# A change to a kernel

A Trainium2 kernel in raw Bass. Each change is traced through the code before it is run; then its result is given, and at the end why.

## The inputs

From the reference program:

~~~python
D_MODEL = 1024
BATCH = 1
SEQ = 1024
DEPTH = 1
PLE_DIM = 256
N_HEADS = 16
N_KV_HEADS = 2
HEAD_DIM = 64
GROUP = N_HEADS // N_KV_HEADS
ATTN_WIDTH = N_HEADS * HEAD_DIM
KV_WIDTH = N_KV_HEADS * HEAD_DIM
CONV_WIDTH = D_MODEL
CONV_KERNEL = 31
WINDOW = 128
BLOCK = 128
ROPE_DIM = HEAD_DIM // 4
ROPE_THETA = 500000.0
N_BRANCH = 2
EPS = 1e-6
MAX_POS_OFFSET = 1024
COL_SIZES = (CONV_WIDTH, CONV_WIDTH, CONV_WIDTH,
             ATTN_WIDTH, KV_WIDTH, KV_WIDTH, ATTN_WIDTH,
             D_MODEL, D_MODEL)
IN_WIDTH = sum(COL_SIZES)
kernel_name = "hybrid_conformer_conv_swa_sink_gated_merge"
_drawn_inputs = setup_inputs
def setup_inputs(seed: int = 0) -> dict:
    key = jax.random.key(seed)
    ks = jax.random.split(key, 20)
    f32 = jnp.float32
    x = jax.random.normal(ks[0], (BATCH, SEQ, D_MODEL), f32)
    p = jax.random.normal(ks[1], (DEPTH, BATCH, SEQ, PLE_DIM), f32)
    offsets = jax.random.randint(ks[2], (BATCH, 1), 0, MAX_POS_OFFSET, dtype=jnp.int32)
    positions = offsets + jnp.arange(SEQ, dtype=jnp.int32)[None, :]
    w_in = jax.random.normal(ks[3], (DEPTH, D_MODEL, IN_WIDTH), f32) * D_MODEL ** -0.5
    ln_pre = 1.0 + 0.05 * jax.random.normal(ks[4], (DEPTH, D_MODEL), f32)
    ln_post = 1.0 + 0.05 * jax.random.normal(ks[5], (DEPTH, D_MODEL), f32)
    w_dw = jax.random.normal(ks[6], (DEPTH, CONV_KERNEL, CONV_WIDTH), f32) * CONV_KERNEL ** -0.5
    b_dw = 0.02 * jax.random.normal(ks[7], (DEPTH, CONV_WIDTH), f32)
    conv_ln_g = 1.0 + 0.05 * jax.random.normal(ks[8], (DEPTH, CONV_WIDTH), f32)
    conv_ln_b = 0.02 * jax.random.normal(ks[9], (DEPTH, CONV_WIDTH), f32)
    w_pw = jax.random.normal(ks[10], (DEPTH, CONV_WIDTH, CONV_WIDTH), f32) * CONV_WIDTH ** -0.5
    sinks = 0.5 * jax.random.normal(ks[11], (DEPTH, N_HEADS), f32)
    w_br_conv = jax.random.normal(ks[12], (DEPTH, CONV_WIDTH, D_MODEL), f32) * CONV_WIDTH ** -0.5
    w_br_attn = jax.random.normal(ks[13], (DEPTH, ATTN_WIDTH, D_MODEL), f32) * ATTN_WIDTH ** -0.5
    w_out = jax.random.normal(ks[14], (DEPTH, D_MODEL, D_MODEL), f32) * D_MODEL ** -0.5
    w_ple_gate = jax.random.normal(ks[15], (DEPTH, D_MODEL, D_MODEL), f32) * D_MODEL ** -0.5
    w_ple_proj = jax.random.normal(ks[16], (DEPTH, PLE_DIM, D_MODEL), f32) * PLE_DIM ** -0.5
    return {"x": x, "p": p, "positions": positions, "w_in": w_in, "ln_pre": ln_pre,
            "ln_post": ln_post, "w_dw": w_dw, "b_dw": b_dw, "conv_ln_g": conv_ln_g,
            "conv_ln_b": conv_ln_b, "w_pw": w_pw, "sinks": sinks, "w_br_conv": w_br_conv,
            "w_br_attn": w_br_attn, "w_out": w_out, "w_ple_gate": w_ple_gate,
            "w_ple_proj": w_ple_proj}
def setup_inputs(seed=0):
    import zlib
    import numpy as np
    out = dict(_drawn_inputs(seed))
    spreads = {}
    factors = {'conv_ln_b': 4.323, 'sinks': 8.0}
    for name, (base, spread) in spreads.items():
        noise = np.random.default_rng([zlib.crc32(name.encode()), seed]).standard_normal(out[name].shape)
        drawn = base * np.exp(spread * noise) if base else spread * noise
        out[name] = __import__('jax').numpy.asarray(drawn.astype(out[name].dtype))
    for name, factor in factors.items():
        out[name] = (out[name] * factor).astype(out[name].dtype)
    return out
~~~

## The kernel

This version passes the check below. Parts that the changes do not touch are left out, as marked.

~~~python
from contextlib import ExitStack
import concourse.bass as bass
from concourse import mybir
F32 = mybir.dt.float32
F32R = mybir.dt.float32r
I32 = mybir.dt.int32
U32 = mybir.dt.uint32
ALU = mybir.AluOpType
ACT = mybir.ActivationFunctionType
AX_X = mybir.AxisListType.X
P = 128
D = 1024
S = 1024
KT = D // P
HALF = 512
# ... lines 16 to 19 left out
NB = S // P
HD = 64
SUB = 32
# ... lines 23 to 33 left out
D0 = 50
# ... lines 35 to 49 left out
NCOL = COL_SGN + 1
def build(nc, dram):
    with ExitStack() as ctx:
        def sem(name):
            return ctx.enter_context(nc.semaphore(name))
        KB = 1024
        start = (nc.sbuf_base + 31) // 32 * 32
        RA, RB, RC, RD, RE = (start + 32 * KB * j for j in range(5))
        W = start + 160 * KB
        G = W + 24 * KB
        def at(name, shape, dt, offset):
            return nc.alloc_sbuf_tensor_at(name, [P] + shape, dt, offset=offset)
        h_hi = at("h_hi", [KT, S], F32R, RA)
        h_lo = at("h_lo", [KT, S], F32R, RB)
# ... lines 64 to 79 left out
        rtmp = at("rtmp", [S], F32, RE + 20 * KB)
        v_t = at("v_t", [S], F32, RE + 24 * KB)
        k_raw = at("k_raw", [S], F32, RE + 28 * KB)
        probs = [at(f"probs{g}", [HEADS // 2, P], F32, RE + KB * (24, 28)[g]) for g in range(2)]
        packs = [at(f"pack{n}", [S], F32, RE + 24 * KB) for n in range(2)]
        pt_all = at("pt_all", [2, HEADS // 2, HD], F32, G + 12 * KB)
        pt_prev = at("pt_prev", [HEADS // 2, HD], F32, RE + 20 * KB)
        gate_val = at("gate_val", [HALF], F32, RE + 22 * KB)
        vstep = at("vstep", [NB - 1, P], F32, RE + 12 * KB)
        o_hi = at("o_hi", [KT, S], F32R, RE)
# ... lines 90 to 93 left out
        y_hi = at("y_hi", [KT, S], F32R, RE)
# ... lines 95 to 98 left out
        x1_hi = at("x1_hi", [KT, S], F32R, RE)
        x1_lo = at("x1_lo", [KT, S], F32R, RD)
        result = at("result", [KT, S], F32, RA)
        ple_all = at("ple_all", [KT, S], F32, RB)
        w_raw = at("w_raw", [2, KT * P], F32, W)
# ... lines 104 to 118 stand in the diff
        small = G + 22 * KB + 4 * ((NCOL + 7) // 8 * 8)
        names = {}
        for name, n in (("half_g", KT), ("half_b", KT), ("mean_sq", 8), ("rstd", 8), ("expo", 8), ("sq_sums", 8), ("sinks", 16),
                        ("smax", 16), ("nmax", 16), ("esink", 16), ("denom", 16), ("rden", 16)):
            names[name] = at(name, [n], F32, small)
            small += 4 * n
# ... lines 125 to 130 stand in the diff
        psb = ctx.enter_context(nc.psum_tensor("psb", [P, 4, HALF], F32))
        consts_loaded = sem("consts_loaded")
# ... lines 133 to 152 left out
        vec = sem("vec")
        pool_own = sem("pool_own")
        sq_made = sem("sq_made")
        trig_ready = sem("trig_ready")
        init_done = sem("init_done")
        p_hi_ready = sem("p_hi_ready")
        p_lo_ready = sem("p_lo_ready")
        ang_ready = sem("ang_ready")
        sin_ready = sem("sin_ready")
        rows_squared = sem("rows_squared")
# ... lines 163 to 167 left out
        diag_ready = sem("diag_ready")
        bcast_done = sem("bcast_done")
# ... lines 170 to 173 left out
        csum_done = sem("csum_done")
        x_again = [sem(f"x_again{n}") for n in range(4)]
        ple_loaded = sem("ple_loaded")
        vstep_ready = sem("vstep_ready")
        half_done = sem("half_done")
# ... lines 179 to 184 stand in the diff
        last_roped = sem("last_roped")
        rope_done = sem("rope_done")
# ... lines 187 to 230 left out
        class Chain:
            def __init__(self, eng, s):
                self.eng, self.s, self.base, self.n = eng, s, 0, 0
            def step(self, ins):
                ins.then_inc(self.s, 1)
                self.n += 1
            def wait(self):
                self.eng.wait_ge(self.s, self.base + self.n)
# ... lines 239 to 260 left out
        def _(sp):
            def load_weights(step, slot, need=None):
                if need is not None:
                    sp.wait_ge(w_lo_ready, need)
                sp.dma_start(w_raw[:, slot, :], WALL[:, step, :]).then_inc(w_loaded[slot], 16)
# ... lines 266 to 339 left out
            def store(h, m):
                sp.wait_ge(out_ready[h], m + 1)
                sp.dma_start(OUT[:, m, h * HALF:(h + 1) * HALF],
                             result[:, m, h * HALF:(h + 1) * HALF]).then_inc(stored, 16)
# ... lines 344 to 349 left out
        def _(pe):
            def product(slot, rhs_hi, rhs_lo, ready=None, kts=KT, wslot=0, wk=0, halves=(0, 1), beside=None):
                for k in range(kts):
                    if beside is not None:
                        beside(k)
                    if ready is not None:
                        pe.wait_ge(lo_ready, ready + k + 1)
                    passes = ((w_hi, rhs_hi), (w_lo, rhs_hi), (w_hi, rhs_lo))
                    for n, (w, r) in enumerate(passes):
                        for h in halves:
                            mm = nc.tensor.matmul(psg[:, slot, h * HALF:(h + 1) * HALF],
# ... lines 361 to 363 left out
                mm.then_inc(tile_done, 1)
            def first_pair():
                order = [(slot, k) for k in range(KT - 3) for slot in range(2)]
                order += [(slot, k) for slot in range(2) for k in range(KT - 3, KT)]
                for slot, k in order:
# ... lines 369 to 373 left out
                    for n, (w, r) in enumerate(((w_hi, h_hi), (w_lo, h_hi), (w_hi, h_lo))):
                        if slot == 0 and n == 2:
                            pe.wait_ge(lo_ready, k + 1)
                        for h in range(2):
                            mm = nc.tensor.matmul(psg[:, slot, h * HALF:(h + 1) * HALF], w[:, slot, k * P:(k + 1) * P],
                                                  r[:, k, h * HALF:(h + 1) * HALF],
                                                  start=(k == 0 and n == 0), stop=(k == KT - 1 and n == 2))
                    if k == KT - 1:
                        mm.then_inc(tile_done, 1)
            def tile(a2, j, rhs_hi, rhs_lo, ready=None, halves=(0, 1), beside=None):
                pe.wait_ge(w_lo_ready, a2 * 2 + (j + PLE_STEPS + 1))
                pe.wait_ge(ps_free[j], a2 + 4)
                product(j, rhs_hi, rhs_lo, ready, wslot=j, halves=halves, beside=beside)
            def pairs(first, last, rhs_hi, rhs_lo, ready=None, halves=(0, 1)):
                with pe.Fori(first // 2, last // 2) as i:
                    tile(i, 0, rhs_hi, rhs_lo, ready, halves)
                    tile(i, 1, rhs_hi, rhs_lo, None, halves)
            def late_pair(first, rhs_hi, rhs_lo, ready, half):
                cols_h = slice(half * HALF, (half + 1) * HALF)
                order = [(0, k) for k in range(KT - 1)] + [(1, 0), (1, 1), (1, 2), (0, KT - 1)]
                order += [(1, k) for k in range(3, KT)]
                for slot, k in order:
                    if k == 0:
                        pe.wait_ge(w_lo_ready, first + slot + PLE_STEPS + 1)
                        pe.wait_ge(ps_free[slot], first // 2 + 4)
                    if slot == 0:
                        pe.wait_ge(lo_ready, ready + k + 1)
                    for n, (w, r) in enumerate(((w_hi, rhs_hi), (w_lo, rhs_hi), (w_hi, rhs_lo))):
                        mm = nc.tensor.matmul(psg[:, slot, cols_h], w[:, slot, k * P:(k + 1) * P], r[:, k, cols_h],
                                              start=(k == 0 and n == 0), stop=(k == KT - 1 and n == 2))
                    if k == KT - 1:
                        mm.then_inc(tile_done, 1)
            def norm_pair(first, rhs_hi, rhs_lo, ready, half, h):
                blocks = (range(NB // 2), range(NB // 2, NB))[h]
                def sum_squares(k):
                    if k == 4:
# ... lines 410 to 416 stand in the diff
                pe.wait_ge(ready, count)
                for c in blocks:
# ... lines 419 to 429 stand in the diff
                cols_k = slice((k * 4 + t % 4) * P, (k * 4 + t % 4 + 1) * P)
                w, r = ((wp_hi, p_hi), (wp_lo, p_hi), (wp_hi, p_lo))[n]
                out = psb[:, 2 + h, :] if slot is None else psg[:, slot, h * HALF:(h + 1) * HALF]
                mm = nc.tensor.matmul(out, w[:, t // 4, cols_k], r[:, k, h * HALF:(h + 1) * HALF],
                                      start=(k == 0 and n == 0), stop=(k == PLE_KT - 1 and n == 2))
                if (k, n, h) == (PLE_KT - 1, 2, 1):
                    mm.then_inc(tile_done, 1)
            def ple_step(t, k):
                for n in range(3):
                    for h in range(2):
                        ple_pass(t, k, n, h)
            def ple_tile(t):
                for k in range(PLE_KT):
                    ple_step(t, k)
            pe.wait_ge(init_done, 1)
            for n in range(WARM_UP):
                nc.tensor.matmul(psb[:, 0, 0:P], ones[:], ones[:], start=True, stop=True)
            for k, h in ((0, 0), (0, 1), (1, 0)):
                pe.wait_ge((w_first_hi, w_hi_ready)[k], 1)
                pe.wait_ge(p_hi_ready, 2 * k + h + 1)
                for t in range(3):
# ... lines 451 to 466 left out
            pe.wait_ge(ple_free, 1)
# ... lines 468 to 475 stand in the diff
            first_pair()
            pairs(A0 + 2, Q0, h_hi, h_lo)
            def turn_values(k):
# ... lines 479 to 481 left out
                for c in range(NB):
                    mm = nc.tensor.transpose(psb[:, 2 + c // 4, (c % 4) * P:(c % 4 + 1) * P], v_t[:, c * P:(c + 1) * P], ident[:])
                mm.then_inc(v_turned, 1)
            tile(Q0 // 2, 0, h_hi, h_lo)
            tile(Q0 // 2, 1, h_hi, h_lo, beside=turn_values)
            pairs(Q0 + 2, C0, h_hi, h_lo)
            def scores(p, jp):
# ... lines 489 to 508 left out
                for j2 in range(2):
                    for sub in range(1 if n == 0 else P // SUB):
                        for par in range(2):
# ... lines 512 to 514 left out
                            first, width = (P, P) if n == 0 else (sub * SUB, P + SUB)
                            keys = n * P - P + first
                            mm = nc.tensor.matmul(psb[out_rows, 2 * jp + par, j2 * 2 * P + first:j2 * 2 * P + first + width],
                                                  qo[rows, 4 * g + 2 * jp + j2, queries],
                                                  kdup[rows, g, keys:keys + width], start=True, stop=True)
                mm.then_inc(scores_done, 1)
            def turn(p):
# ... lines 522 to 527 left out
                for jp in range(2):
                    for h in range(4):
                        for side in range(2):
                            queries = slice(side * HD, side * HD + HD)
                            bank, first = turn_place(p, side, jp)
                            mm = nc.tensor.transpose(psg_banks[:, bank, first + h * HD:first + h * HD + HD],
                                                     probs[g][queries, 4 * jp + h, :], ident[queries, queries])
                mm.then_inc(turned, 1)
# ... lines 536 to 545 left out
            def outputs(p):
# ... lines 547 to 561 left out
                for side in range(2):
                    for par in range(2):
                        mm = nc.tensor.matmul(out_of(p, side, par), vmix[:, n, gs], heads_of(pt_all[:, side], par),
                                              start=(n == 0), stop=True)
                mm.then_inc(pv_done, 1)
            def attention(p):
# ... lines 568 to 582 left out
                for k in range(KT):
                    if (p, k) in ((1, 6), (2, 5)):
                        turn(p - 1)
                    for m, (w, r) in enumerate(((w_hi, h_hi), (w_lo, h_hi), (w_hi, h_lo))):
                        mm = nc.tensor.matmul(gate_bank(p), w[:, t % 2, k * P:(k + 1) * P], r[:, k, half],
                                              start=(k == 0 and m == 0), stop=(k == KT - 1 and m == 2))
                mm.then_inc((half_done, tile_done)[h], 1)
# ... lines 590 to 596 left out
                elif k == 5:
                    outputs(LAST_P)
# ... lines 599 to 607 stand in the diff
            pe.wait_ge(o_ready, LAST_P - 1)
            tile(D0 // 2, 0, h_hi, h_lo, beside=attention_end)
            pe.wait_ge(o_ready, 2 * NB)
# ... lines 611 to 617 stand in the diff
            late_pair(H0, m_hi, m_lo, 4 * KT, 0)
            pairs(H0 + 2, H0 + KT, m_hi, m_lo, None, (0,))
# ... lines 620 to 623 left out
            pairs(I0 + 2, I1, x1_hi, x1_lo, None, (0,))
            pairs(I1, TILES, x1_hi, x1_lo, 6 * KT, (1,))
        @block.gpsimd
        def _(pool):
            own = Chain(pool, pool_own)
            nc.gpsimd.memset(ones[:], 1.0).then_inc(init_done, 1)
            own.step(nc.gpsimd.memset(expo[:], -0.5))
            pool.wait_ge(init_done, 1)
            own.wait()
            own.step(nc.gpsimd.tensor_tensor(rstd[:], ones[:, 0:NB], expo[:], ALU.pow))
            nc.gpsimd.memset(sums[:], 0.0).then_inc(csum_done, 1)
            def rsqrt(n, c=slice(0, NB)):
                pool.wait_ge(msq_ready, n)
                own.wait()
                nc.gpsimd.tensor_tensor(rstd[:, c], mean_sq[:, c], expo[:, c], ALU.pow).then_inc(rstd_ready, 1)
# ... lines 639 to 641 left out
            own.step(nc.gpsimd.tensor_tensor(cos_t[:], v_t[:], v_t[:], ALU.mult))
            own.wait()
            nc.gpsimd.tensor_scalar(cos_t[:], cos_t[:], -2.0, 1.0, ALU.mult, ALU.add).then_inc(trig_ready, 1)
            nc.gpsimd.tensor_scalar(sin_t[:], sin_t[:], cols[:, COL_SGN:COL_SGN + 1], None, ALU.mult).then_inc(trig_ready, 1)
            pool.wait_ge(mean_done, 1)
            nc.gpsimd.memset(sums[:], 0.0).then_inc(var_summed, 1)
# ... lines 648 to 651 left out
        def _(act):
            def settled():
                act.nop(nofuse=True)
            def high(a2, j):
                act.wait_ge(w_loaded[j % 2], (a2 + j // 2) * 16 + 16)
                act.wait_ge(tile_done, a2 * 2 + (j + KT - 1))
                nc.scalar.activation(w_hi[:, j % 2, :], w_raw[:, j % 2, :], ACT.Copy).then_inc(w_hi_ready, 1)
# ... lines 659 to 662 left out
            def split_high(dst, k, src, scale=1.0):
                settled()
                nc.scalar.activation(dst[:, k, :], src, ACT.Copy, scale=scale).then_inc(hi_ready, 1)
# ... lines 666 to 668 left out
            nc.scalar.activation(wp_hi[:, 0, 0:FIRST], wp_raw[:, 0, 0:FIRST], ACT.Copy).then_inc(w_first_hi, 1)
            for n, (k, part) in enumerate(P_PARTS):
                if n == 2:
                    act.wait_ge(wp_loaded[0], 16)
                    nc.scalar.activation(wp_hi[:, 0, FIRST:], wp_raw[:, 0, FIRST:], ACT.Copy).then_inc(w_hi_ready, 1)
                act.wait_ge(p_loaded[min(n, 2)], 16)
                nc.scalar.activation(p_hi[:, k, part], p_raw[:, k, part], ACT.Copy).then_inc(p_hi_ready, 1)
            def read_ple(t):
# ... lines 677 to 679 left out
                nc.scalar.activation(ple_out[:, t, :], src, ACT.Copy).then_inc(ple_freed(t), PLE_FREES[t])
# ... lines 681 to 684 left out
            def first_high(j):
                act.wait_ge(w_loaded[j], 16)
                nc.scalar.activation(w_hi[:, j, :], w_raw[:, j, :], ACT.Copy).then_inc(w_hi_ready, 1)
# ... lines 688 to 693 left out
            nc.scalar.activation(wp_hi[:, 1, :], wp_raw[:, 1, :], ACT.Copy).then_inc(w_hi_ready, 1)
# ... lines 695 to 738 left out
            def query_pair(i, conv_over=False):
                for j in range(2):
# ... lines 741 to 745 left out
                    nc.scalar.activation(qo[:, i * 2 + j, :], psg[:, j, :], ACT.Copy).then_inc(ps_free[j], 1)
# ... lines 747 to 750 left out
            nc.scalar.activation(vmix[upper_half], turned_values[upper_half], ACT.Copy).then_inc(v_ready, 1)
            nc.scalar.activation(vmix[lower_half, 1:], turned_values[lower_half, 0:NB - 1], ACT.Copy).then_inc(v_ready, 1)
            nc.scalar.activation(vmix[lower_half, 0, :], turned_values[lower_half, 0, :], ACT.Copy).then_inc(v_ready, 1)
            query_pair(1)
            query_pair(2, True)
            nc.scalar.activation(v_last[lower_half], turned_values[lower_half, NB - 1, :], ACT.Copy).then_inc(v_ready, 1)
            query_pair(KT // 2 - 1)
            def copy_turned(p):
                act.wait_ge(turned, p + 1)
                act.wait_ge(pv_done, p)
                if p == LAST_P:
                    for side in range(2):
                        nc.scalar.activation(pt_all[:, side].rearrange("p h q -> p (h q)"), psg_banks[:, 2 + side, :],
                                             ACT.Copy).then_inc(pt_copied, 1)
                    return
                nc.scalar.activation(pt_all[:, 0].rearrange("p h q -> p (h q)"), psg_banks[:, whole_bank(p), :],
                                     ACT.Copy).then_inc(pt_copied, 1)
                nc.scalar.activation(pt_all[:, 1].rearrange("p (jp h) q -> p jp (h q)", jp=2),
                                     psg_banks[:, bank_pair(p), 0:QUARTER], ACT.Copy).then_inc(pt_copied, 1)
# ... lines 770 to 783 left out
            def copy_outputs(p):
# ... lines 785 to 788 left out
                nc.scalar.activation(qo[:, 4 * g:4 * g + 4, n * P:(n + 1) * P].rearrange("p m (b q) -> p b m q", b=2),
                                     psg_banks[:, bank_pair(p + 1), QUARTER:HALF].rearrange("p b (m q) -> p b m q", m=4), ACT.Copy).then_inc(o_ready, 1)
            def gate_half(p):
# ... lines 792 to 802 left out
                nc.scalar.activation(gate_val[:], gate_bank(p), ACT.Copy).then_inc((half_free, ps_free[n % 2])[h], 1)
# ... lines 804 to 810 left out
            for p in range(2 * NB):
# ... lines 812 to 819 left out
                if p > 0:
                    copy_turned(p - 1)
# ... lines 822 to 827 stand in the diff
            copy_turned(2 * NB - 1)
            spill_gate(NB - 1)
# ... lines 830 to 837 left out
            for m in range(KT):
                a2, j = (D0 + m) // 2, m % 2
# ... lines 840 to 855 left out
                nc.scalar.activation((tanh_t, work)[k % 2][:], conv[:, k, :], ACT.Tanh, bias=half_b[:, k:k + 1],
                                     scale=half_g[:, k:k + 1]).then_inc(ln_tanh, 1)
# ... lines 858 to 864 stand in the diff
                if m == 0:
                    act.wait_ge(tile_done, E0 + KT)
# ... lines 867 to 889 left out
            def x_back(h, k):
                act.dma_start(x_ring[:, k % 4, :], XT[:, k, h * HALF:(h + 1) * HALF]).then_inc(x_again[k % 4], 16)
# ... lines 892 to 901 left out
            def x1_high(h, k):
                half = slice(h * HALF, (h + 1) * HALF)
                act.wait_ge(full_ready, (3 + h) * KT + k + 1)
                nc.scalar.activation(x1_hi[:, k, half], wout[:, k, half], ACT.Copy).then_inc(hi_ready, 1)
# ... lines 906 to 933 left out
        def _(dve):
# ... lines 935 to 938 left out
            def low(step, slot):
                dve.wait_ge(w_hi_ready, step + 1)
                nc.vector.tensor_tensor(w_lo[:, slot, :], w_raw[:, slot, :], w_hi[:, slot, :].bitcast(F32),
                                        ALU.subtract).then_inc(w_lo_ready, 1)
            def tile_low(t):
                low(t + PLE_STEPS, t % 2)
            def split_low(dst, hi, k, src, count, scale=1.0):
                dve.wait_ge(hi_ready, count)
                stt(dst[:, k, :], src, scale, hi[:, k, :].bitcast(F32), ALU.mult, ALU.subtract).then_inc(lo_ready, 1)
            def variance(n, c=slice(0, NB)):
                dve.wait_ge(msq_done, n - 2)
                nc.vector.tensor_scalar(mean_sq[:, c], psb[:, 2, c], 1.0 / D, EPS, ALU.mult, ALU.add).then_inc(msq_ready, 1)
# ... lines 951 to 962 stand in the diff
            for n, (k, part) in enumerate(P_PARTS):
                if n == 2:
                    dve.wait_ge(w_hi_ready, 1)
                    nc.vector.tensor_tensor(wp_lo[:, 0, FIRST:], wp_raw[:, 0, FIRST:], wp_hi[:, 0, FIRST:].bitcast(F32),
                                            ALU.subtract).then_inc(w_lo_ready, 1)
                dve.wait_ge(p_hi_ready, n + 1)
                nc.vector.tensor_tensor(p_lo[:, k, part], p_raw[:, k, part], p_hi[:, k, part].bitcast(F32),
                                        ALU.subtract).then_inc(p_lo_ready, 1)
            def read_ple(t):
                slot = ple_slot(t)
                src = psb[:, 2:4, :].rearrange("p b s -> p (b s)") if slot is None else psg[:, slot, :]
# ... lines 974 to 978 left out
            nc.vector.tensor_tensor(wp_lo[:, 1, :], wp_raw[:, 1, :], wp_hi[:, 1, :].bitcast(F32),
                                    ALU.subtract).then_inc(w_lo_ready, 1)
            read_ple(2)
            first, second = slice(0, NB // 2), slice(NB // 2, NB)
            variance_of_rows(first)
            read_ple(3)
            dve.wait_ge(ident_loaded, 16)
            diagonal(1, first)
            read_ple(4)
            variance_of_rows(second)
            diagonal(2, second, at=NB // 2)
# ... lines 990 to 996 stand in the diff
                    stt(conv[:, k, :], conv[:, k, :], col("ln_pre", k), banks01, ALU.mult, ALU.mult).then_inc(full_ready, 1)
                if k > 0:
                    dve.wait_ge(ple_spilled[k - 1], 16)
                    split_low(h_lo, h_hi, k - 1, conv[:, k - 1, :], k)
            taps = cols[:, COL_TAPS:COL_TAPS + KT * TAPS]
            own.step(nc.vector.tensor_scalar(taps, taps, 0.5, None, ALU.mult))
            own.step(nc.vector.tensor_scalar(half_g[:], cols[:, COL["ln_g"]:COL["ln_g"] + KT], 0.5, None, ALU.mult))
            own.step(nc.vector.tensor_scalar(half_b[:], cols[:, COL["ln_b"]:COL["ln_b"] + KT], 0.5, None, ALU.mult))
            dve.wait_ge(tile_done, KT)
            dve.wait_ge(pos_loaded, 16)
            own.step(nc.vector.tensor_copy(v_t[:], k_raw[:].bitcast(I32)))
            own.wait()
            own.step(nc.vector.tensor_scalar(cos_t[:], v_t[:], cols[:, COL_INV:COL_INV + 1], None, ALU.mult))
            own.wait()
            own.step(nc.vector.tensor_scalar(sin_t[:], cos_t[:], 0.15915494309189535, MAGIC, ALU.mult, ALU.add))
            own.wait()
            own.step(nc.vector.tensor_scalar(sin_t[:], sin_t[:], MAGIC, None, ALU.subtract))
            tile_low(2)
            for part in TWO_PI:
                own.wait()
                own.step(stt(cos_t[:], sin_t[:], -part, cos_t[:], ALU.mult, ALU.add))
            own.wait()
# ... lines 1019 to 1022 left out
            def conv_input(i):
# ... lines 1024 to 1027 left out
                stt(u[i % 2][:, PAD:], tanh_t[:], 1.0, psg[:, 1, :], ALU.add, ALU.mult).then_inc(ps_free[1], 1)
            def add_to_mean(i):
                dve.wait_ge(conv_done, i + 2)
                dve.wait_ge(csum_done, i + 1)
                nc.vector.tensor_tensor(sums[:], sums[:], conv[:, i, :], ALU.add).then_inc(csum_done, 1)
            def conv_steps():
                for i in range(KT):
# ... lines 1035 to 1051 left out
                    own.wait()
# ... lines 1053 to 1065 left out
            def rope(n, rows, columns, loaded):
# ... lines 1067 to 1071 left out
                own.wait()
                own.step(nc.vector.tensor_tensor(rotated, rotated, sin_t[0:rows, columns], ALU.mult))
                own.step(nc.vector.tensor_tensor(t, t, cos_t[0:rows, columns], ALU.mult))
                own.wait()
# ... lines 1076 to 1104 left out
            def maxima(p, jp):
# ... lines 1106 to 1109 left out
                if n == 0:
                    four_scores = probs[g][:, 4 * jp:4 * jp + 4, :]
                    stt(four_scores, heads(upper_q[:], 4), NEG, score_banks(jp)[:, :, P:], ALU.mult, ALU.add).then_inc(prev_used, 1)
# ... lines 1113 to 1118 left out
            def with_sinks(p):
                g8 = slice(8 * (p % 2), 8 * (p % 2) + 8)
                own.wait()
                own.step(stt(smax[:, g8], smax[:, g8], SCALE, sinks[:, g8], ALU.mult, ALU.max))
                own.wait()
                own.step(nc.vector.tensor_scalar(nmax[:, g8], smax[:, g8], -1.0, None, ALU.mult))
                own.wait()
                nc.vector.tensor_tensor(esink[:, g8], sinks[:, g8], smax[:, g8], ALU.subtract).then_inc(max_ready, 1)
            def normalise(p):
# ... lines 1128 to 1131 left out
                own.wait()
                own.step(nc.vector.reciprocal(rden[:, g8], denom[:, g8]))
                own.wait()
                for jp in range(2):
                    hs = four(g, jp)
                    four_probs = probs[g][:, 4 * jp:4 * jp + 4, :]
                    nc.vector.tensor_tensor(four_probs, four_probs,
                                            rden[:, hs].rearrange("p (h a) -> p h a", a=1).to_broadcast([P, 4, P]),
                                            ALU.mult).then_inc(probs_ready, 1)
            def mask_turned(p, side):
# ... lines 1142 to 1146 left out
                nc.vector.tensor_tensor(pt_prev[rows], pt_all[rows, side],
                                        mixed[rows, rows].rearrange("p (a q) -> p a q", a=1).to_broadcast([HD, HEADS // 2, HD]),
                                        ALU.mult).then_inc(pt_masked, 1)
            def gate_half(p):
# ... lines 1151 to 1158 left out
                stt(ring[:, n % 2, half], tanh_t[:, half], 1.0, gate_val[:], ALU.add, ALU.mult).then_inc(gated, 1)
# ... lines 1160 to 1163 left out
            def value_steps():
                dve.wait_ge(v_ready, 4)
                upper_half, lower_half = slice(0, HD), slice(HD, P)
                nc.vector.tensor_tensor(vstep[upper_half], vmix[upper_half, 0:NB - 1, :], vmix[upper_half, 1:NB, :],
                                        ALU.subtract).then_inc(vstep_ready, 1)
                nc.vector.tensor_tensor(vstep[lower_half, 0:NB - 2, :], vmix[lower_half, 2:NB, :], vmix[lower_half, 1:NB - 1, :],
                                        ALU.subtract).then_inc(vstep_ready, 1)
                nc.vector.tensor_tensor(vstep[lower_half, NB - 2, :], v_last[lower_half], vmix[lower_half, NB - 1, :],
                                        ALU.subtract).then_inc(vstep_ready, 1)
            for p in range(2 * NB):
# ... lines 1174 to 1183 left out
                    rope_in_place(KT - 1, LAST_PARTS[2], 3, rtmp[:, 0:2 * P], rtmp[:, 2 * P:4 * P])
                if p == 2:
# ... lines 1186 to 1191 stand in the diff
                    mask_turned(p - 1, 1)
                normalise(p)
# ... lines 1194 to 1197 left out
            def centre(c):
                dve.wait_ge(mean_done, 1)
                stt(conv[:, c, :], banks01, -1.0 / D, conv[:, c, :], ALU.mult, ALU.add).then_inc(centred, 1)
            def add_to_variance(c):
                dve.wait_ge(sq_made, c + 1)
                dve.wait_ge(var_summed, c + 1)
                nc.vector.tensor_tensor(sums[:], sums[:], ring[:, c % 2, :], ALU.add).then_inc(var_summed, 1)
            own.wait()
            for m in range(KT):
# ... lines 1207 to 1213 stand in the diff
                dve.wait_ge(ps_free[j], a2 + 5)
                nc.vector.tensor_tensor(qo[:, m, :], qo[:, m, :], work[:], ALU.mult).then_inc(full_ready, 1)
# ... lines 1216 to 1218 left out
                split_low(o_lo, o_hi, m, qo[:, m, :], m + (KT + 1), 0.5)
                if m < KT // 2:
# ... lines 1221 to 1227 stand in the diff
                own.step(nc.vector.tensor_scalar(conv[:, k, :], conv[:, k, :], col("ln_g", k), col("ln_b", k), ALU.mult, ALU.add))
                own.wait()
                stt(conv[:, k, :], (tanh_t, work)[k % 2][:], 1.0, conv[:, k, :], ALU.add, ALU.mult).then_inc(ln_full, 1)
# ... lines 1231 to 1235 left out
            for m in range(KT):
# ... lines 1237 to 1247 left out
                stt(merged[:, m, :], ring[:, j, :], 1.0, psg[:, j, :], ALU.add, ALU.mult).then_inc(ps_free[j], 1)
                tile_low(E0 + m + 2)
            c_low(KT - 1)
            with dve.Fori(0, KT // 2) as i:
                for j in range(2):
# ... lines 1253 to 1255 left out
                    nc.vector.tensor_tensor(work[:], psg[:, j, :], ring[:, j, :], ALU.mult).then_inc(ps_free[j], 1)
                    low(i * 2 + (j + F0 + 2 + PLE_STEPS), j)
                    split_low(y_lo, y_hi, m, work[:], m + (3 * KT + 1), 0.5)
            with dve.Fori(0, KT // 2) as i:
                for j in range(2):
# ... lines 1261 to 1263 left out
                    stt(work[:], ring[:, j, :], 1.0, psg[:, j, :], ALU.add, ALU.mult).then_inc(ps_free[j], 1)
# ... lines 1265 to 1268 left out
            own.step(nc.vector.memset(sums[:], 0.0))
            own.wait()
            def add_square(a2, j, m, h):
                half = slice(h * HALF, (h + 1) * HALF)
                dve.wait_ge(ps_free[j], a2 + 5)
                dve.wait_ge(sq_used, m + h * KT)
# ... lines 1275 to 1281 stand in the diff
                nc.vector.tensor_tensor(wout[:, k, half], wout[:, k, half], x_ring[:, k % 4, :], ALU.add).then_inc(full_ready, 1)
            def x1_low(h, k):
                half = slice(h * HALF, (h + 1) * HALF)
                dve.wait_ge(hi_ready, (5 + h) * KT + k + 1)
                nc.vector.tensor_tensor(x1_lo[:, k, half], wout[:, k, half], x1_hi[:, k, half].bitcast(F32),
                                        ALU.subtract).then_inc(lo_ready, 1)
# ... lines 1288 to 1292 left out
            def gate_tiles(h, ms):
                half = slice(h * HALF, (h + 1) * HALF)
                for m in ms:
                    dve.wait_ge(ps_free[m % 2], (I0 + h * KT + m) // 2 + 5)
                    own.step(stt(result[:, m, half], result[:, m, half], 1.0, ple_all[:, m, half], ALU.add, ALU.mult))
                own.wait()
                for m in ms:
                    stt(result[:, m, half], result[:, m, half], 0.5, wout[:, m, half], ALU.mult, ALU.add).then_inc(out_ready[h], 1)
            with dve.Fori(0, KT // 2) as i:
                for j in range(2):
                    add_square(i + H0 // 2, j, i * 2 + j, 0)
                    low(i * 2 + (j + H0 + 2 + PLE_STEPS), j)
# ... lines 1305 to 1318 stand in the diff
            for m in range(KT):
                if m < KT - 2:
# ... lines 1321 to 1326 left out
def kernel(x, p, positions, w_in, ln_pre, ln_post, w_dw, b_dw, conv_ln_g, conv_ln_b,
# ... lines 1328 to 1336 left out
    first = np.stack([glu, val, gconv, gattn], axis=2).reshape(P, 4 * KT, KT * P)
    ple = k_major(np.asarray(w_ple_proj)[0]).reshape(P, PLE_STEPS, 4, PLE_KT, P).transpose(0, 1, 3, 2, 4).reshape(P, PLE_STEPS, KT * P)
    weights = np.concatenate([ple, first, k, v, q, cgate, agate] +
# ... lines 1340 to 1347 left out
    part, free = np.arange(P)[:, None], np.arange(P)[None, :]
# ... lines 1349 to 1368 left out
~~~

## The check

Each version is built for the chip and then run in the instruction-level simulator with its race detector on. The run must end, and the outputs must be finite and agree with the reference within bounds. A version can fail by a data race, a semaphore race, a deadlock, NaN or inf, wrong values, a read of memory that it has not written, or a refusal by the build. The simulator fills memory that was never written with NaN and refuses most reads of bytes that still belong to an earlier tile. The race detector takes semaphore waits and drains, with what follows from them, as order. Queue order serves between TensorE's matmuls and transposes, except in the row-tile case below; on another engine it does not order a compute instruction's write after an earlier compute instruction's read, whatever the distance. It also counts as data races, when nothing orders them, two engines on one PSUM bank and 32-partition quadrant, reads included; two matmuls from different row tiles of one tiling mode into one bank and quadrant; and two Pool instructions in which different Q7 cores both read or both write the same 16 partitions, the cores being counted from each operand's start partition. A wait on an engine's compute instruction covers its earlier compute instructions. Most reads of SBUF or PSUM bytes last written under another tensor's name are refused, padding included.

## Change 1, to the kernel above

~~~diff
--- before.py
+++ after.py
@@ -104,15 +104,20 @@
         w_hi = at("w_hi", [2, KT * P], F32R, W + 8 * KB)
         w_lo = at("w_lo", [2, KT * P], F32R, W + 16 * KB)
         tanh_t = at("tanh_t", [S], F32, G)
-        diag = at("diag", [NB, P], F32, G)
-        diag_ln = at("diag_ln", [NB, P], F32, G + 4 * KB)
+        diag_hi = at("diag_hi", [NB, P], F32R, G)
+        diag_lo = at("diag_lo", [NB, P], F32R, G + 4 * KB)
+        diag_ln_hi = at("diag_ln_hi", [NB, P], F32R, G + 4 * KB)
+        diag_ln_lo = at("diag_ln_lo", [NB, P], F32R, G + 8 * KB)
         x_ring = at("x_ring", [4, HALF], F32, G + 4 * KB)
         ring = at("ring", [2, S], F32, G + 4 * KB)
         work = at("work", [S], F32, G + 12 * KB)
         square = at("square", [HALF], F32, G + 14 * KB)
         sums = at("sums", [S], F32, G + 16 * KB)
+        sums_lo = at("sums_lo", [S], F32R, G + 16 * KB)
+        sums_hi = at("sums_hi", [S], F32R, RE + 16 * KB)
         ident = at("ident", [P], F32, G + 20 * KB)
         ones = at("ones", [P], F32, G + 20 * KB + 512)
+        ones_r = at("ones_r", [P], F32R, G + 20 * KB + 512)
         mixed = at("mixed", [P], F32, G + 21 * KB)
         upper_q = at("upper_q", [P], F32, G + 21 * KB + 512)
         cols = at("cols", [NCOL], F32, G + 22 * KB)
@@ -125,6 +130,9 @@
         half_g, half_b, mean_sq, rstd, expo, sq_sums = (names[n] for n in (
             "half_g", "half_b", "mean_sq", "rstd", "expo", "sq_sums"))
         sinks, smax, nmax, esink, denom, rden = (names[n] for n in ("sinks", "smax", "nmax", "esink", "denom", "rden"))
+        rstd_hi = at("rstd_hi", [NB], F32R, small)
+        rstd_lo = at("rstd_lo", [NB], F32, small + 4 * NB)
+        small += 8 * NB
         v_last = cols[:, COL_TAPS:COL_TAPS + P]
         assert small <= nc.sbuf_usable_end
         psg = ctx.enter_context(nc.psum_tensor("psg", [P, 2, S], F32))
@@ -179,6 +187,9 @@
         half_free = sem("half_free")
         gated = sem("gated")
         mean_done = sem("mean_done")
+        sums_hi_ready = sem("sums_hi_ready")
+        sums_lo_ready = sem("sums_lo_ready")
+        diag_lo_ready = sem("diag_lo_ready")
         centred = sem("centred")
         packed = [sem(f"packed{n}") for n in range(2)]
         unpacked = [sem(f"unpacked{n}") for n in range(2)]
@@ -410,7 +421,7 @@
                         mean_square(sq_used, (h + 1) * KT, blocks)
                 def roots(k):
                     if k == 1:
-                        broadcast(h + 4, (h,))
+                        broadcast(h + 4, (h,), diag_hi, diag_hi[:, NB // 2:])
                 tile(first // 2, 0, rhs_hi, rhs_lo, ready, (half,), sum_squares)
                 tile(first // 2, 1, rhs_hi, rhs_lo, None, (half,), roots)
             def mean_square(ready, count, blocks=range(NB), bank=2):
@@ -419,11 +430,13 @@
                     mm = nc.tensor.matmul(psb[:, bank, c:c + 1], sums[:, c * P:(c + 1) * P], ones[:, 0:1],
                                           start=True, stop=True)
                 mm.then_inc(msq_done, 1)
-            def broadcast(n, banks=(0, 1), source=diag, first=0):
-                pe.wait_ge(diag_ready, n)
-                dg = source[:].rearrange("p c q -> p (c q)")
-                for h, bank in enumerate(banks, first):
-                    mm = nc.tensor.matmul(psb[:, bank, :], ones[:], dg[:, h * HALF:(h + 1) * HALF], start=True, stop=True)
+            def broadcast(n, banks=(0, 1), hi=diag_hi, lo=diag_lo):
+                for part, (source, ready) in enumerate(((hi, diag_ready), (lo, diag_lo_ready))):
+                    pe.wait_ge(ready, n)
+                    dg = source[:].rearrange("p c q -> p (c q)")
+                    for h, bank in enumerate(banks):
+                        mm = nc.tensor.matmul(psb[:, bank, :], ones_r[:], dg[:, h * HALF:(h + 1) * HALF],
+                                              start=(part == 0), stop=(part == 1))
                 mm.then_inc(bcast_done, 1)
             def ple_pass(t, k, n, h):
                 slot = ple_slot(t)
@@ -468,8 +481,7 @@
             ple_tile(5)
             pe.wait_ge(ps_free[1], 2)
             ple_step(6, 0)
-            broadcast(1, (0,))
-            broadcast(2, (1,), first=1)
+            broadcast(2)
             ple_step(6, 1)
             pe.wait_ge(ple_free, 2)
             ple_tile(7)
@@ -599,9 +611,12 @@
             def conv_mean(k):
                 if k != 1:
                     return
-                pe.wait_ge(csum_done, KT + 1)
-                for h in range(2):
-                    mm = nc.tensor.matmul(psb[:, h, :], ones[:], sums[:, h * HALF:(h + 1) * HALF], start=True, stop=True)
+                pe.wait_ge(sums_hi_ready, 1)
+                pe.wait_ge(sums_lo_ready, 1)
+                for part, source in enumerate((sums_hi, sums_lo)):
+                    for h in range(2):
+                        mm = nc.tensor.matmul(psb[:, h, :], ones_r[:], source[:, h * HALF:(h + 1) * HALF],
+                                              start=(part == 0), stop=(part == 1))
                 mm.then_inc(mean_done, 1)
             pe.wait_ge(half_free, NB)
             pe.wait_ge(pt_copied, 2 * LAST_P)
@@ -611,7 +626,7 @@
             tile(D0 // 2, 1, h_hi, h_lo, beside=conv_mean)
             pairs(D0 + 2, D0 + 6, h_hi, h_lo)
             tile(D0 // 2 + 3, 0, h_hi, h_lo, beside=lambda k: mean_square(var_summed, KT + 1) if k == 1 else None)
-            tile(D0 // 2 + 3, 1, h_hi, h_lo, beside=lambda k: broadcast(3, source=diag_ln) if k == 1 else None)
+            tile(D0 // 2 + 3, 1, h_hi, h_lo, beside=lambda k: broadcast(3, hi=diag_ln_hi, lo=diag_ln_lo) if k == 1 else None)
             pairs(E0, F0, o_hi, o_lo, KT)
             pairs(F0, G0, c_hi, c_lo, 2 * KT)
             pairs(G0, H0, y_hi, y_lo, 3 * KT)
@@ -822,6 +837,9 @@
                 exps(p)
                 if p > 0 and p % 2 == 0:
                     spill_gate(p // 2 - 1)
+                if p == 12:
+                    act.wait_ge(csum_done, KT + 1)
+                    nc.scalar.activation(sums_hi[:], sums[:], ACT.Copy).then_inc(sums_hi_ready, 1)
             gate_half(2 * NB - 1)
             next_high(2 * NB - 1)
             copy_outputs(2 * NB - 2)
@@ -858,7 +876,7 @@
             def c_high(k):
                 act.wait_ge(ln_full, k + 1)
                 split_high(c_hi, k, conv[:, k, :], 0.5)
-            act.wait_ge(bcast_done, 3)
+            act.wait_ge(bcast_done, 2)
             for m in range(KT):
                 a2, j = (E0 + m) // 2, m % 2
                 load_gate(m, j, a2)
@@ -951,12 +969,19 @@
             def variance_of_rows(c):
                 dve.wait_ge(rows_squared, c.stop)
                 nc.vector.tensor_scalar(mean_sq[:, c], sq_sums[:, c], 1.0 / D, EPS, ALU.mult, ALU.add).then_inc(msq_ready, 1)
-            def diagonal(n, c=slice(0, NB), into=diag, at=0):
+            def diagonal(n, c=slice(0, NB), hi=diag_hi, lo=diag_lo, at=0):
                 k = c.stop - c.start
                 dve.wait_ge(rstd_ready, n)
-                nc.vector.tensor_tensor(into[:, at:at + k, :], ident[:].rearrange("p (a q) -> p a q", a=1).to_broadcast([P, k, P]),
-                                        rstd[:, c].rearrange("p (c a) -> p c a", a=1).to_broadcast([P, k, P]),
-                                        ALU.mult).then_inc(diag_ready, 1)
+                def scaled(into, factors, ready):
+                    nc.vector.tensor_tensor(into[:, at:at + k, :], ident[:].rearrange("p (a q) -> p a q", a=1).to_broadcast([P, k, P]),
+                                            factors[:, c].rearrange("p (c a) -> p c a", a=1).to_broadcast([P, k, P]),
+                                            ALU.mult).then_inc(ready, 1)
+                own.step(nc.vector.tensor_copy(rstd_hi[:, c], rstd[:, c]))
+                scaled(hi, rstd, diag_ready)
+                own.wait()
+                own.step(nc.vector.tensor_tensor(rstd_lo[:, c], rstd[:, c], rstd_hi[:, c].bitcast(F32), ALU.subtract))
+                own.wait()
+                scaled(lo, rstd_lo, diag_lo_ready)
             dve.wait_ge(w_first_hi, 1)
             nc.vector.tensor_tensor(wp_lo[:, 0, 0:FIRST], wp_raw[:, 0, 0:FIRST], wp_hi[:, 0, 0:FIRST].bitcast(F32),
                                     ALU.subtract).then_inc(w_first_lo, 1)
@@ -990,7 +1015,7 @@
             tile_low(0)
             tile_low(1)
             dve.wait_ge(consts_loaded, 16)
-            dve.wait_ge(bcast_done, 2)
+            dve.wait_ge(bcast_done, 1)
             for k in range(KT + 1):
                 if k < KT:
                     dve.wait_ge(x_loaded[k], 16)
@@ -1186,6 +1211,9 @@
                     rope_in_place(KT - 1, LAST_PARTS[3], 4, rtmp[:, 0:2 * P], rtmp[:, 2 * P:4 * P])
                 if p == 3:
                     value_steps()
+                if p == 14:
+                    dve.wait_ge(sums_hi_ready, 1)
+                    nc.vector.tensor_tensor(sums_lo[:], sums[:], sums_hi[:].bitcast(F32), ALU.subtract).then_inc(sums_lo_ready, 1)
                 if p > 0:
                     mask_turned(p - 1, 0)
                     next_low(p - 1)
@@ -1207,7 +1235,7 @@
                 a2, j = (D0 + m) // 2, m % 2
                 if m == 6:
                     variance(3)
-                    diagonal(3, into=diag_ln)
+                    diagonal(3, hi=diag_ln_hi, lo=diag_ln_lo)
                 dve.wait_ge(tanh_ready, m + (2 * KT + 1))
                 stt(work[:], tanh_t[:], 1.0, psg[:, j, :], ALU.add, ALU.mult).then_inc(ps_free[j], 1)
                 tile_low(D0 + m + 2)
@@ -1221,7 +1249,7 @@
                     add_to_variance(2 * m)
                     add_to_variance(2 * m + 1)
             def norm_scale(k):
-                dve.wait_ge(bcast_done, 3)
+                dve.wait_ge(bcast_done, 2)
                 nc.vector.tensor_tensor(conv[:, k, :], conv[:, k, :], banks01, ALU.mult).then_inc(ln_scaled, 1)
             def norm_finish(k):
                 dve.wait_ge(ln_tanh, k + 1)
@@ -1275,7 +1303,7 @@
                 nc.vector.tensor_tensor(sums[:, half], sums[:, half], square[:], ALU.add).then_inc(sq_used, 1)
             def x1_full(h, k):
                 half = slice(h * HALF, (h + 1) * HALF)
-                dve.wait_ge(bcast_done, 4 + h)
+                dve.wait_ge(bcast_done, 3 + h)
                 own.step(stt(wout[:, k, half], wout[:, k, half], col("ln_post", k), psb[:, h, :], ALU.mult, ALU.mult))
                 own.wait()
                 dve.wait_ge(x_again[k % 4], 16 * (2 * h + k // 4 + 1))
@@ -1305,14 +1333,14 @@
             for m in range(KT):
                 if m == 0:
                     variance(4, slice(0, NB // 2))
-                    diagonal(4, slice(0, NB // 2))
+                    diagonal(4, slice(0, NB // 2), lo=diag_hi[:, NB // 2:])
                 some_x1(0, m)
                 add_square((H0 + KT + m) // 2, m % 2, m, 1)
                 tile_low(H0 + KT + m + 2)
             for m in range(KT):
                 if m == 0:
                     variance(5, slice(NB // 2, NB))
-                    diagonal(5, slice(NB // 2, NB))
+                    diagonal(5, slice(NB // 2, NB), lo=diag_hi[:, NB // 2:])
                 some_x1(1, m)
                 tile_low(I0 + m + 2)
             dve.wait_ge(ple_loaded, 32)
~~~

### Trace

1. Hunks, in order.
- Allocation: `diag`/`diag_ln` become F32R `diag_hi` (G), `diag_lo` and `diag_ln_hi` (G+4K), `diag_ln_lo` (G+8K). `sums_lo` takes the offset of `sums` (G+16K), `sums_hi` is at RE+16K, and `ones_r` takes the offset of `ones` (G+20K+512).
- `small`: adds `rstd_hi` and `rstd_lo`, 64 bytes in all.
- Three new semaphores: `sums_hi_ready`, `sums_lo_ready`, `diag_lo_ready`.
- `roots`, `broadcast`: a hi and a lo pass accumulate into psb banks 0/1, with `ones_r` stationary.
- The early broadcasts (1 and 2) merge into `broadcast(2)`.
- `conv_mean`: two-part product of `sums_hi` and `sums_lo`.
- Layer-norm broadcast: takes the new names.
- ACT at p == 12 makes `sums_hi`; DVE at p == 14 makes `sums_lo`.
- `diagonal`: four DVE instructions.
- `bcast_done` thresholds drop by one; the calls of `diagonal` take new arguments.

2. Do the `bcast_done` counts agree? Calls are `broadcast(2)`, `broadcast(3)`, then `broadcast(h + 4, ...)` for h = 0 and 1, so increments end at 1, 2, 3, 4. Waits are `bcast_done, 1` before the h product, `2` in `norm_scale` and on ACT, and `3 + h` in `x1_full`. They match call for call.

3. `diag_ready` and `diag_lo_ready`: `diagonal` runs with n = 1, 2, 3, 4, 5, and each run adds one to both. The broadcasts wait for 2, 3, 4 and 5 on each. The counts are reachable and have one producer, DVE.

4. Can the merged broadcast deadlock? `broadcast(2)` needs `diagonal(2, second, ...)` on DVE. It stands where the old second broadcast stood, after `ple_step(6, 0)`, and the old one already waited for `diag_ready` 2. `diagonal` adds only `own.wait()` on DVE's own steps. No new cycle is visible.

5. Shapes in the late half: `diagonal(4, slice(0, 4), lo=diag_hi[:, NB // 2:])` writes blocks 0-3 for hi and blocks 4-7 for lo, with `at` = 0 and k = 4. `broadcast(4, (0,), diag_hi, diag_hi[:, NB // 2:])` reads `dg[:, 0:512]` from each: blocks 0-3, then 4-7. For h = 1, `enumerate(banks)` gives h = 0 and bank = 1, so again columns 0:512, and `diagonal(5)` writes at 0 too. These agree. `diagonal(5)` overwrites blocks that broadcast 4 reads; `variance(5)` waits for `msq_done`, which PE increments in the later norm pair, after broadcast 4 in PE order. The Trainium skill says matmuls complete in program order, so this is covered.

6. PSUM accumulation: for bank 0 the order is hi with `start=True`, then lo with `start=False`; bank 1 likewise. In `broadcast(2)` the order is hi bank 0, hi bank 1, lo bank 0, lo bank 1. Each bank has its own start, and the zero region is one bank, so neither clears the other. The same holds in `conv_mean`; the main matmuls of the tile that interleave go to `psg`, which is other banks.

7. `diagonal` arithmetic: `rstd_hi` is `rstd` rounded to F32R. `hi` is ident times `rstd`, rounded on output to F32R, the same value on the diagonal. `rstd_lo` is the remainder through `.bitcast(F32)` of the same tensor, so the name holds. The wait before the subtraction covers `tensor_copy`; the wait before `scaled(lo, ...)` covers the subtraction. Reusing `rstd_hi[:, c]` in later calls follows completed steps.

8. `sums_hi`: ACT waits for `csum_done` KT+1 = 9, which is one memset plus eight `add_to_mean`. DVE waits for `sums_hi_ready` before `sums_lo` overwrites `sums` in place, so the ACT read is over. The subtraction reads `sums` under the name it was last written with, and PE reads `sums_lo` as written. Pool's memset of `sums` waits for `mean_done`, after PE's reads. The position of `add_to_mean` relative to p == 14 is in lines left out, so whether p == 12 can wait there cannot be seen.

9. `sums_hi` at RE+16K..20K: `vstep` is 7 × 512 bytes from RE+12K and ends at RE+15.5K; `pt_prev` begins at RE+20K. Row 4 of `o_hi` covers those bytes, and is written after tile D0+4, well past `conv_mean` in D0+1. Other tenants in lines 64 to 79 are left out.

10. Now `ones_r`: who writes these bytes under that name? The declaration is `ones_r = at("ones_r", [P], F32R, G + 20 * KB + 512)`. It is a separate tensor and not a bitcast of `ones`. The only fill shown is Pool's `nc.gpsimd.memset(ones[:], 1.0).then_inc(init_done, 1)`, under the name `ones`. The new name occurs in the diff in three places: its allocation, `matmul(psb[:, bank, :], ones_r[:], ...)` in `broadcast`, and the `conv_mean` matmul. The left-out lines are untouched by the change and predate the name, so they cannot write it.

11. Does anything soften this? `wait_ge(init_done, 1)` before the warm-up orders the memset, so it is not a race, and the value would be an exact 1.0 in any rounding. But the check refuses most reads of bytes last written under another tensor's name. The first meeting is `broadcast(2)`, between `ple_step(6, 0)` and `ple_step(6, 1)`: its first matmul loads `ones_r`, whose 512 bytes per partition were last written as `ones`. The other new aliases, `sums_lo`, `sums_hi` and the `diag` tiles, are each written whole under their own names before being read; this one is not.

12. A second possibility is the build: an F32R operand without an F32R producer might be refused. The Trainium skill does not say so, and nothing printed shows such a refusal. For space, 64 bytes are added under the assertion; the total is not formable from the printed lines and the growth is tiny.

13. Weighing: counts, banks, orders and the late halves close. The unwritten name `ones_r` is certain on every schedule and is met early, at the first broadcast. The forecast is a refused read of memory that holds another tensor's data, with a build refusal as the lesser alternative.

Verdict before the run: it reads memory that it has not written, or goes out of bounds (chance of passing: 6 in 100).

### Result

The version read memory that it had not written, or went out of bounds.

~~~text
RuntimeError: Attempt to read data for sbuf tensor ones_r_109 (id: 66) accessed memory that's potentially conflicting with
  - ones_108 (line 61, 
~~~

## Trying a fix

Steps 10 and 11 found this fault. The refused tensor `ones_r_109` is `ones_r`, and the conflicting owner `ones_108` is `ones`; the message is cut after "line 61,". The repair must write `ones_r` as F32R and keep F32 readers on that same name.

~~~diff
--- before.py
+++ after.py
@@ -117,6 +117,7 @@
         sums_hi = at("sums_hi", [S], F32R, RE + 16 * KB)
         ident = at("ident", [P], F32, G + 20 * KB)
-        ones = at("ones", [P], F32, G + 20 * KB + 512)
+        ones_raw = at("ones", [P], F32, G + 20 * KB + 512)
         ones_r = at("ones_r", [P], F32R, G + 20 * KB + 512)
+        ones = ones_r[:].bitcast(F32)
         mixed = at("mixed", [P], F32, G + 21 * KB)
         upper_q = at("upper_q", [P], F32, G + 21 * KB + 512)
@@ -455,5 +456,5 @@
                 for k in range(PLE_KT):
                     ple_step(t, k)
-            pe.wait_ge(init_done, 1)
+            pe.wait_ge(init_done, 2)
             for n in range(WARM_UP):
                 nc.tensor.matmul(psb[:, 0, 0:P], ones[:], ones[:], start=True, stop=True)
@@ -642,7 +643,7 @@
         def _(pool):
             own = Chain(pool, pool_own)
-            nc.gpsimd.memset(ones[:], 1.0).then_inc(init_done, 1)
+            nc.gpsimd.memset(ones_raw[:], 1.0).then_inc(init_done, 1)
             own.step(nc.gpsimd.memset(expo[:], -0.5))
-            pool.wait_ge(init_done, 1)
+            pool.wait_ge(init_done, 2)
             own.wait()
             own.step(nc.gpsimd.tensor_tensor(rstd[:], ones[:, 0:NB], expo[:], ALU.pow))
@@ -983,4 +984,6 @@
                 own.wait()
                 scaled(lo, rstd_lo, diag_lo_ready)
+            dve.wait_ge(init_done, 1)
+            nc.vector.tensor_copy(ones_r[:], ones_raw[:]).then_inc(init_done, 1)
             dve.wait_ge(w_first_hi, 1)
             nc.vector.tensor_tensor(wp_lo[:, 0, 0:FIRST], wp_raw[:, 0, 0:FIRST], wp_hi[:, 0, 0:FIRST].bitcast(F32),
~~~

DVE turns the memset into an F32R write of `ones_r` before Pool or PE reads it: both now wait for `init_done` 2. The F32 products read a bitcast of that name, so neither use meets foreign bytes. No space is added, and DVE's increment follows its own wait. The remaining risk is a second fault at the new offsets of `diag_lo` or `sums_hi`, whose other tenants are likely in lines left out. Chance of passing: 62 in 100.

The patched version passed the check.

The result confirms that the F32R copy under `ones_r`, with the F32 readers moved to its bitcast, ends the refused read; the patched version was not run on a chip. By the code the copy puts the same 1.0 back over the same bytes, so the patch satisfies the check's rule on names and changes no value that a chip would read. The waits for `init_done` 2 order that new write. "must write `ones_r` as F32R" goes too far: neither a write by bitcast alone nor separate bytes for `ones_r` was tried. The change is kept whole. The risk at `diag_lo` and `sums_hi`, a guess at left-out lines, did not show.

## Why change 1 failed

The check's stated rule decides: most reads of bytes last written under another tensor's name are refused, and this one was, even at an equal address and with equal contents. Before the change `broadcast` read `ones[:]`, the name that Pool's memset had written. The message does not name the reading instruction; likely it is the first matmul of `broadcast(2)`, the earliest use shown.

By the code a chip would read the same address, holding 1.0, after `wait_ge(init_done, 1)`. This read by itself therefore concerns only the checker; no chip run shows it.

The trace in hindsight. The forecast was right, and by the real cause. Step 10 decided it, by asking who writes the bytes under `ones_r`; step 11 placed the first meeting at `broadcast(2)`, which the message does not contradict.

Step 8 left the place of `add_to_mean` open and step 9 the other tenants of the `sums_hi` bytes, both on left-out lines. The patched version keeps that code, so the check found no deadlock, race or refused read there. Step 12's doubt, a build refusal of an F32R operand without an F32R producer, is settled for this kernel: the failing version was built and got as far as a refused read.

To carry over. When a change lays a second tensor name over existing bytes, look for a write under the new name before its first read. A reader of the old name that comes after that write, with no new write under the old name in between, is in most cases refused: it then has to go through the new name, by a bitcast where the dtype differs, or the new name needs bytes of its own.
